# A change to a kernel

A Trainium2 kernel in Tile for eight cores. Each change is traced through the code before it is run; then its result is given, and at the end why.

## The inputs

From the reference program:

~~~python
D_MODEL = 1024
BATCH = 1
SEQ = 512
DEPTH = 2
N_HEADS = 16
HEAD_DIM = D_MODEL // N_HEADS
D_FF = ((8 * D_MODEL // 3 + 127) // 128) * 128
CONV_WIDTH = 3
CHUNK = 64
Q_BLOCK = 128
N_A_LAYERS = DEPTH // 2
N_B_LAYERS = DEPTH - N_A_LAYERS
RMS_EPS = 1e-6
FORGET_BIAS = 3.0
kernel_name = "yoco_stickbreak_fox_convffn"
_drawn_inputs = setup_float32
def setup_float32(seed: int = 0) -> dict:
    key = jax.random.key(0)
    ks = jax.random.split(key, 20)
    D, F, H = D_MODEL, D_FF, N_HEADS
    def w(k, shape, fan_in):
        return jax.random.normal(k, shape, jnp.float32) * fan_in ** -0.5
    def gain(k, shape):
        return 1.0 + 0.1 * jax.random.normal(k, shape, jnp.float32)
    return {
        "x": jax.random.normal(ks[0], (BATCH, SEQ, D), jnp.float32),
        "sb_pre_g": gain(ks[1], (N_A_LAYERS, D)),
        "sb_w_qkv": w(ks[2], (N_A_LAYERS, D, 3 * D), D),
        "sb_w_o": w(ks[3], (N_A_LAYERS, D, D), D),
        "sb_post_g": gain(ks[4], (N_A_LAYERS, D)),
        "kv_norm_g": gain(ks[5], (D,)),
        "w_kvf": w(ks[6], (D, 2 * D + H), D),
        "b_f": FORGET_BIAS + 0.5 * jax.random.normal(ks[7], (H,), jnp.float32),
        "fox_pre_g": gain(ks[8], (N_B_LAYERS, D)),
        "fox_w_q": w(ks[9], (N_B_LAYERS, D, D), D),
        "fox_w_o": w(ks[10], (N_B_LAYERS, D, D), D),
        "fox_post_g": gain(ks[11], (N_B_LAYERS, D)),
        "ffn_pre_g": gain(ks[12], (DEPTH, D)),
        "w_up": w(ks[13], (DEPTH, D, 2 * F), D),
        "conv_w": w(ks[14], (DEPTH, CONV_WIDTH, 2 * F), CONV_WIDTH),
        "conv_b": 0.02 * jax.random.normal(ks[15], (DEPTH, 2 * F), jnp.float32),
        "w_down": w(ks[16], (DEPTH, F, D), F),
        "ffn_post_g": gain(ks[17], (DEPTH, D)),
    }
def setup_float32(seed=0):
    import zlib
    import numpy as np
    out = dict(_drawn_inputs(seed))
    spreads = {}
    factors = {}
    for name, (base, spread) in spreads.items():
        noise = np.random.default_rng([zlib.crc32(name.encode()), seed]).standard_normal(out[name].shape)
        drawn = base * np.exp(spread * noise) if base else spread * noise
        out[name] = __import__('jax').numpy.asarray(drawn.astype(out[name].dtype))
    for name, factor in factors.items():
        out[name] = (out[name] * factor).astype(out[name].dtype)
    return out
def setup_inputs():
    return {k: jnp.asarray(v).astype(jnp.bfloat16) for k, v in setup_float32(0).items()}
~~~

## The kernel

This version passes the check below.

~~~python
from concourse import bass, mybir
BF = mybir.dt.bfloat16
F16 = mybir.dt.float16
F32 = mybir.dt.float32
AF = mybir.ActivationFunctionType
OP = mybir.AluOpType
AX = mybir.AxisListType
D, S, H, HD, F, KD = 1024, 512, 16, 64, 2816, 8
FC = F // 8
EPS = 1e-6
NEG = -1e30
GROUPS = [list(range(8))]
NCH = 2
T = S // NCH
TC = T // 8
MT = [(0, 128), (128, 128), (256, 96)]
I32 = mybir.dt.int32
LNEXP = "natural_log_exp_and_others"
def input_shard_spec():
    return {}
def pack_blocks(c):
    t0, t1 = c * T, (c + 1) * T
    segs = []
    for j in range(t1 // 128):
        lo = max(j * 128, t0)
        segs.append((j, lo - t0, t1 - lo))
    banks = []
    for j, lo, w in segs:
        for b in banks:
            if sum(x[2] for x in b) + w <= 512:
                b.append((j, lo, w))
                break
        else:
            banks.append([(j, lo, w)])
    return banks
def kernel(tc, ins, outs):
    nc = tc.nc
    out = outs[0]
    PE, ACT, DVE, POOL, SP = nc.tensor, nc.scalar, nc.vector, nc.gpsimd, nc.sync
    mm = PE.matmul
    NB = T // 128
    import contextlib
    st = contextlib.ExitStack()
    with st:
        sb = st.enter_context(tc.sbuf_pool(name="sb", bufs=1))
        wk = st.enter_context(tc.sbuf_pool(name="wk", bufs=2))
        psp = st.enter_context(tc.psum_pool(name="psp", bufs=6))
        psx = st.enter_context(tc.psum_pool(name="psx", bufs=2))
        def ps(dt=F32):
            return psp.tile([128, 512 if dt == F32 else 1024], dt, name="ps", tag="ps")
        def aux(dt=F32):
            return psx.tile([128, 512 if dt == F32 else 1024], dt, name="aux", tag="aux")
        def many(name, shape):
            return [sb.tile(shape, BF, name=f"{name}{c}") for c in range(NCH)]
        r_o = [many(f"ro{l}", [128, 8, TC]) for l in range(2)]
        r_x = [many(f"rx{l}", [128, 8, KD, TC]) for l in range(3)]
        r_y = [[many(f"ry{l}{q}", [128, 8, 4 * TC]) for q in range(2)] for l in range(2)]
        r_f = many("rf", [128, 8, D * TC // 128])
        shared = [t[:] for grp in r_o for t in grp]
        shared += [t[:] for a in r_x for t in a]
        shared += [t[:] for a in r_y for b in a for t in b]
        shared += [t[:] for t in r_f]
        cc = st.enter_context(
            tc.collective(replica_groups=GROUPS, shared_outs=shared, sems=len(shared))
        )
        sem_iter = iter(cc.sems)
        def allgather(dst, src):
            s = next(sem_iter)
            cc.remote_dma_broadcast_einops(dst, src, remote_sem=s, repeat="R p f -> S p R f")
            cc.wait_inc(s, 16, acquire=[dst])
        def alltoall(dst, src):
            s = next(sem_iter)
            cc.remote_dma_broadcast_einops(dst, src, remote_sem=s, rearrange="R p S f -> S p R f")
            cc.wait_inc(s, 16, acquire=[dst])
        x = ins["x"]
        xt = [None] * 4
        def load_x(i):
            t = wk.tile([128, D], BF, name=f"xt{i}", tag="k2", bufs=4)
            SP.dma_start(out=t[:], in_=x[0, i * 128:(i + 1) * 128, :])
            xt[i] = t
        def g2(name):
            a = ins[name]
            a = a[:] if len(a.shape) == 1 else a[:, :]
            return a.flatten().rearrange("(k c) -> k c", c=128)
        for i in range(4):
            load_x(i)
        prm0 = sb.tile([8, 128], BF, name="prm0")
        prm = sb.tile([128, 128], BF, name="prm")
        DVE.memset(prm[:], 0.0)
        ACT.dma_start(out=prm0[:], in_=g2("sb_pre_g"))
        pid = SP.partition_id()
        w_qkv = sb.tile([128, KD, 3, 128], BF, name="w_qkv", tag="wq")
        for i in range(3):
            SP.dma_start(out=w_qkv[:, :, i, :],
                         in_=ins["sb_w_qkv"][0, :, bass.ds(pid * 128 + i * D, 128)].rearrange("(k p) f -> p k f", p=128))
        zero = sb.tile([128, 512], BF, name="zero")
        DVE.memset(zero[:], 0.0)
        def warm(n, w=512):
            p = ps()
            for _ in range(n):
                mm(p[:, 0:w], zero[:, 0:128], zero[:, 0:w], start=True, stop=True)
        eps = sb.tile([128, 1], F32, name="eps")
        POOL.memset(eps[:], EPS)
        def const(name, dt, fill, op, other, pattern=-1):
            t = sb.tile([128, 128], dt, name=name)
            POOL.memset(t[:], other)
            if op is not None:
                POOL.affine_select(out=t[:], in_=t[:], compare_op=op, fill=fill, base=0,
                                   pattern=[[pattern, 128]], channel_multiplier=-pattern)
            return t
        ident = const("ident", BF, 1.0, OP.not_equal, 0.0)
        onef = const("onef", F32, None, None, 1.0)
        msb = const("msb", BF, NEG, OP.is_gt, 0.0, 1)
        ntri = const("ntri", F16, 0.0, OP.is_ge, -1.0)
        nones = const("nones", F16, None, None, -1.0)
        ones = const("ones", BF, None, None, 1.0 / D)
        one1 = const("one1", BF, None, None, 1.0)
        mfx = const("mfx", BF, NEG, OP.is_ge, 0.0)
        mfxt = const("mfxt", BF, NEG, OP.is_ge, 0.0, 1)
        tri = const("tri", F32, 0.0, OP.is_ge, 1.0, 1)
        def after(inst, prev, cls=mybir.DependencyClass.NoSync):
            tc.add_manual_dep(inst.ins, prev.ins.name,
                              mybir.DependencyInfo(cls, mybir.DependencyReason.DATA), reason="order")
        class Table:
            load, users = None, []
        def table(name):
            t = ACT.preload_act_table_set(name)
            for u in Table.users + ([Table.load] if Table.load else []):
                after(t, u)
            Table.load, Table.users = t, []
        def act(*a, **k):
            i = ACT.activation(*a, **k)
            after(i, Table.load)
            Table.users.append(i)
            return i
        table("softplus")
        pending = []
        def gate(inst, n=1):
            for _ in range(n):
                if pending:
                    d = pending.pop(0)()
                    if inst is not None:
                        after(d, inst, mybir.DependencyClass.Sync)
        row = 8
        for name in ("sb_post_g", "kv_norm_g", "fox_pre_g", "fox_post_g", "ffn_pre_g", "ffn_post_g"):
            a = g2(name)
            n = a.shape[0]
            SP.dma_start(out=prm[row:row + n, :], in_=a)
            row += n
        assert row == 72
        xo = []
        for c in range(NCH):
            t = sb.tile([TC, D], BF, name=f"xo{c}")
            SP.dma_start(out=t[:], in_=x[0, bass.ds(pid * TC + c * T, TC), :])
            xo.append(t)
        def w_load(name, dst, src):
            pending.append(lambda: SP.dma_start(out=dst, in_=src))
        def load_o(name):
            t = sb.tile([128, KD, D], BF, name="t_" + name, tag="wo")
            for h in range(4):
                w_load(name, t[:, 2 * h:2 * h + 2, :],
                       ins[name][0, h * 256:(h + 1) * 256, :].rearrange("(k p) f -> p k f", p=128))
            return t
        def load_up(l):
            t = sb.tile([128, KD, 2, FC], BF, name=f"w_up{l}")
            for h in range(2):
                for g in range(2):
                    w_load("up", t[:, 4 * h:4 * h + 4, g, :],
                           ins["w_up"][l, h * 512:(h + 1) * 512, bass.ds(pid * FC + g * F, FC)].rearrange(
                               "(k p) f -> p k f", p=128))
            return t
        def load_dn(l):
            t = sb.tile([128, 3, D], BF, name=f"w_dn{l}")
            w = ins["w_down"][l]
            w_load("dn", t[:, 0:2, :], w[bass.ds(pid * FC, 256), :].rearrange("(m p) f -> p m f", m=2))
            w_load("dn", t[0:96, 2, :], w[bass.ds(pid * FC + 256, 96), :])
            return t
        w_o0 = load_o("sb_w_o")
        gate(None, 4)
        cw = ins["conv_w"][:, :, :].rearrange("l t (g f) -> (l t g) f", g=2)
        SP.dma_start(out=prm[72:96, :], in_=cw[:, bass.ds(pid * FC, 256)].rearrange("a (m c) -> a m c", m=2))
        SP.dma_start(out=prm[96:108, 0:96], in_=cw[:, bass.ds(pid * FC + 256, 96)])
        cb = ins["conv_b"][:, :].rearrange("l (g f) -> (l g) f", g=2)
        SP.dma_start(out=prm[108:116, :], in_=cb[:, bass.ds(pid * FC, 256)].rearrange("a (m c) -> a m c", m=2))
        SP.dma_start(out=prm[116:120, 0:96], in_=cb[:, bass.ds(pid * FC + 256, 96)])
        bfb = sb.tile([128, 2], BF, name="bfb")
        SP.dma_start(out=bfb[:], in_=ins["b_f"][bass.ds(pid * 2, 2)].partition_broadcast(128))
        w_up0 = load_up(0)
        gate(None, 4)
        w_dn0 = load_dn(0)
        w_kv = sb.tile([128, KD, 386], BF, name="w_kv", tag="wq")
        for dst, name, off in ((128, "w_kvf", D), (258, "fox_w_q", 0), (0, "w_kvf", 0)):
            a = ins[name] if name == "w_kvf" else ins[name][0]
            w_load("kv", w_kv[:, :, dst:dst + 128],
                   a[:, bass.ds(pid * 128 + off, 128)].rearrange("(k p) f -> p k f", p=128))
        w_load("kv", w_kv[:, :, 256:258],
               ins["w_kvf"][:, bass.ds(pid * 2 + 2 * D, 2)].rearrange("(k p) f -> p k f", p=128))
        w_o1 = load_o("fox_w_o")
        w_up1 = load_up(1)
        w_dn1 = load_dn(1)
        par = sb.tile([128, 128], F32, name="par")
        gpre = sb.tile([128, 8], F32, name="gpre")
        def load_gpre():
            pp = aux(BF)
            PE.transpose(pp[:, 0:8], prm0[:], ident[0:8, 0:8])
            DVE.tensor_copy(gpre[:], pp[:, 0:8])
        def fold_qk(k):
            DVE.tensor_scalar(w_qkv[:, k, 0:2], w_qkv[:, k, 0:2], gpre[:, k:k + 1], None, OP.mult)
        def fold_v():
            for k in range(KD):
                POOL.tensor_scalar(w_qkv[:, k, 2], w_qkv[:, k, 2], gpre[:, k:k + 1], None, OP.mult)
        taps = [sb.tile([128, 3, 2, 3, 128], BF, name=f"taps{l}") for l in range(2)]
        def load_taps(l, eng, prev):
            for m in range(3):
                n = MT[m][1]
                for g in range(2):
                    for t in range(3):
                        after(eng.tensor_scalar(taps[l][0:n, m, g, t, :], ident[0:n, :], tap(l, t, g, m), None, OP.mult),
                              prev)
        def load_par():
            pp = aux(BF)
            PE.transpose(pp[:, 0:128], prm[:], ident[:])
            DVE.tensor_copy(par[:], pp[:, 0:128])
        def gain(r):
            return par[:, r:r + 8].unsqueeze(2).to_broadcast([128, 8, TC])
        def tap(l, t, g, m):
            r = 72 + ((l * 3 + t) * 2 + g) * 2 + m if m < 2 else 96 + (l * 3 + t) * 2 + g
            return par[0:MT[m][1], r:r + 1]
        def cbias(l, g, m):
            r = 108 + (l * 2 + g) * 2 + m if m < 2 else 116 + l * 2 + g
            return par[0:MT[m][1], r:r + 1]
        kv_folds = []
        def fold_kv(n, prev):
            for i in range(len(kv_folds), min(len(kv_folds) + n, 2 * KD)):
                k = i // 2
                lo, hi, row = (0, 258, 16) if i % 2 == 0 else (258, 386, 24)
                d = DVE.tensor_scalar(w_kv[:, k, lo:hi], w_kv[:, k, lo:hi], par[:, row + k:row + k + 1], None, OP.mult)
                after(d, prev)
                kv_folds.append(d)
        def newton_rsqrt(v, n, tg):
            w = wk.tile([128, 4, n], F32, name="nw" + tg)
            y, a = w[:, 0, :], w[:, 1, :]
            DVE.tensor_scalar(y.bitcast(I32), v.bitcast(I32), -0.5, 1597463007.0, OP.mult, OP.add)
            for it in range(2):
                DVE.scalar_tensor_tensor(a, y, -0.5, y, OP.mult, OP.mult)
                DVE.tensor_tensor(a, a, v, OP.mult)
                y2 = w[:, 2 + it, :]
                DVE.scalar_tensor_tensor(y2, a, 1.5, y, OP.add, OP.mult)
                y = y2
            return y
        aT = [sb.tile([128, KD, T], BF, name=f"aT{c}") for c in range(NCH)]
        xs = sb.tile([128, 4], F32, name="xs")
        rbc = sb.tile([128, S], F32, name="rbc")
        def x_sq(i):
            junk = wk.tile([128, D], BF, name="junk", tag="jk")
            if i % 2 == 0:
                ACT.activation(junk[:], xt[i][:], AF.Square, accum_out=xs[:, i:i + 1])
            else:
                DVE.scalar_tensor_tensor(junk[:], xt[i][:], 1.0, xt[i][:], OP.mult, OP.mult,
                                         accum_out=xs[:, i:i + 1])
        def x_tr(i):
            p = ps(BF)
            for k in range(KD):
                PE.transpose(p[:, k * 128:(k + 1) * 128], xt[i][:, k * 128:(k + 1) * 128], ident[:])
            return p
        def x_cp(i, p):
            c, b = i // NB, i % NB
            pv = p[:].rearrange("p (k t) -> p k t", k=KD)
            if i == 0:
                DVE.tensor_copy(aT[c][:, :, b * 128:(b + 1) * 128], pv)
            else:
                ACT.copy(aT[c][:, :, b * 128:(b + 1) * 128], pv)
        def x_newton():
            DVE.tensor_scalar(xs[:], xs[:], 1.0 / D, EPS, OP.mult, OP.add)
            return newton_rsqrt(xs[:], 4, "x")
        def x_bc(c, r):
            p = aux()
            for b in range(NB):
                i = c * NB + b
                dgf = wk.tile([128, 128], F32, name="dgf")
                if c == 0:
                    ACT.mul(dgf[:], ident[:], r[:, i:i + 1])
                else:
                    DVE.tensor_scalar(dgf[:], ident[:], r[:, i:i + 1], None, OP.mult)
                mm(p[:, b * 128:(b + 1) * 128], onef[:], dgf[:], start=True, stop=True)
            ACT.copy(rbc[:, c * T:(c + 1) * T], p[:, 0:T])
        hT = []
        def init_h():
            for c in range(NCH):
                p = aux(BF)
                for k in range(KD):
                    PE.transpose(p[:, k * TC:(k + 1) * TC], xo[c][:, k * 128:(k + 1) * 128], ident[0:TC, 0:TC])
                h = sb.tile([128, KD, TC], F32, name=f"h{c}")
                i = DVE.tensor_copy(h[:], p[:, 0:KD * TC].rearrange("p (k t) -> p k t", k=KD))
                hT.append(h)
            return i
        def proj(name, c, w_of, rhs_of, out_of):
            p = ps()
            for k in range(KD):
                mm(p[:, 0:T], w_of(k), rhs_of(c, k), start=k == 0, stop=k == KD - 1)
            t = sb.tile([128, T], BF, name=f"{name}{c}")
            out_of(t[:], p[:, 0:T])
            return t
        def rhs_a(c, k):
            return aT[c][:, k, :]
        def scaled(c, s):
            def f(o, p):
                DVE.scalar_tensor_tensor(o, p, s, rbc[:, c * T:(c + 1) * T], OP.mult, OP.mult)
            return f
        def v_proj(c, lhs_of, w_of, n, p):
            for b in range(NB):
                for k in range(KD):
                    for lo, hi, lhs in lhs_of(c, b):
                        mm(p[lo:hi, b * n:(b + 1) * n], lhs(k), w_of(k), start=k == 0, stop=k == KD - 1,
                           skip_group_check=True)
            return p
        def sb_scores(c, qT, kT):
            banks = pack_blocks(c)
            where = {}
            z, L = {}, {}
            for bi in reversed(range(len(banks))):
                for h in range(2):
                    hp = slice(h * 64, h * 64 + 64)
                    p = ps()
                    o = 0
                    for (j, lo, w) in banks[bi]:
                        where[j] = (bi, o, lo, w)
                        kc, kj = (j * 128) // T, (j * 128) % T
                        mm(p[:, o:o + w], kT[kc][hp, kj:kj + 128], qT[c][hp, lo:lo + w],
                           start=o == 0, stop=True, skip_group_check=True)
                        if j * 128 >= c * T:
                            mm(p[:, o:o + 128], ident[:], msb[:], start=False, stop=True, skip_group_check=True)
                        o += w
                    lt = wk.tile([128, 512], F16, name=f"L{c}{h}{bi}", bufs=1)
                    act(lt[:, 0:o], p[:, 0:o], AF.Softplus)
                    z[h, bi], L[h, bi] = p, lt
            return banks, where, z, L
        def sb_weights(c, state):
            banks, where, z, L = state
            W = {}
            for bi in reversed(range(len(banks))):
                for h in range(2):
                    p = z[h, bi]
                    o_all = sum(s[2] for s in banks[bi])
                    for (j, lo, w) in banks[bi]:
                        _, o, _, _ = where[j]
                        mm(p[:, o:o + w], ntri[:], L[h, bi][:, o:o + w], start=False, stop=True, skip_group_check=True)
                        for j2, (b2, o2, lo2, w2) in where.items():
                            if j2 > j:
                                mm(p[:, o + lo2 - lo:o + lo2 - lo + w2], nones[:], L[h, b2][:, o2:o2 + w2],
                                   start=False, stop=True, skip_group_check=True)
                    wt = wk.tile([128, 512], BF, name=f"W{c}{h}{bi}", tag="w1", bufs=8)
                    act(wt[:, 0:o_all], p[:, 0:o_all], AF.Exp)
                    W[h, bi] = wt
            return where, W
        def sb_values(c, state, vT):
            where, W = state
            po = aux()
            js = sorted(where)
            for j in js:
                for h in range(2):
                    hp = slice(h * 64, h * 64 + 64)
                    bi, o, lo, w = where[j]
                    vc, vj = (j * 128) // T, j % NB
                    mm(po[hp, lo:lo + w], vT[vc][:, vj, hp], W[h, bi][:, o:o + w],
                       start=j == 0, stop=j == js[-1], skip_group_check=True)
            o_sb = wk.tile([128, T], BF, name="o_sb")
            i = DVE.tensor_copy(o_sb[:], po[:, 0:T])
            return o_sb, i
        FB = sb.tile([128, 2, S], F32, name="FB")
        Fcol = sb.tile([128, S // 128, 2], F32, name="Fcol")
        def forget(c, pv):
            f = wk.tile([128, NB, 2], F32, name="f")
            DVE.tensor_tensor(f[:], pv[:, 0:NB * 130].rearrange("p (b f) -> p b f", f=130)[:, :, 128:130],
                              bfb[:].unsqueeze(1).to_broadcast([128, NB, 2]), OP.add)
            e = wk.tile([128, NB, 2], F32, name="e")
            ACT.activation(e[:], f[:], AF.Abs)
            act(e[:], e[:], AF.Exp, scale=-1.0)
            act(e[:], e[:], AF.Ln, bias=1.0)
            nl = wk.tile([128, NB, 2], F32, name="nl")
            DVE.scalar_tensor_tensor(nl[:], f[:], 0.0, e[:], OP.min, OP.subtract)
            p = ps()
            for b in range(NB):
                for h in range(2):
                    t = wk.tile([128, 128], F32, name="trn", bufs=4)
                    DVE.tensor_scalar(t[:], tri[:], nl[:, b, h:h + 1], -1.0, OP.mult, OP.mult)
                    mm(p[:, (b * 2 + h) * 128:(b * 2 + h + 1) * 128], onef[:], t[:], start=True, stop=True)
            pc = ps()
            DVE.tensor_scalar(nl[:], nl[:], -1.0, None, OP.mult)
            for b in range(NB):
                mm(pc[:, b * 2:b * 2 + 2], tri[:], nl[:, b, :], start=True, stop=True)
            for b in range(NB):
                j = c * NB + b
                pb = p[:, b * 256:(b + 1) * 256].rearrange("p (h t) -> p h t", h=2)
                o = FB[:, :, j * 128:(j + 1) * 128]
                if j == 0:
                    DVE.tensor_copy(o, pb)
                    DVE.tensor_copy(Fcol[:, j, :], pc[:, b * 2:b * 2 + 2])
                else:
                    carry = FB[:, :, j * 128 - 1:j * 128]
                    DVE.tensor_tensor(o, pb, carry.to_broadcast([128, 2, 128]), OP.add)
                    DVE.tensor_tensor(Fcol[:, j, :], pc[:, b * 2:b * 2 + 2], FB[:, :, j * 128 - 1], OP.add)
        def fox(c, qT, kT, vT, mid=lambda: None):
            mx = wk.tile([128, 2, NB], F32, name="mx")
            dgs = {}
            for h in range(2):
                hp = slice(h * 64, h * 64 + 64)
                for b in range(NB):
                    w = (c * NB + b + 1) * 128
                    p = ps()
                    for kc in range(c + 1):
                        n = min(T, w - kc * T)
                        mm(p[:, kc * T:kc * T + n], qT[c][hp, b * 128:(b + 1) * 128], kT[kc][hp, 0:n],
                           start=kc == 0, stop=True, skip_group_check=True)
                    mm(p[:, w - 128:w], ident[:], mfx[:], start=False, stop=True, skip_group_check=True)
                    lg = wk.tile([128, 512], F32, name="lg", tag="jk")
                    DVE.tensor_tensor_reduce(lg[:, 0:w], p[:, 0:w], FB[:, h, 0:w], 1.0, -3e38, OP.add, OP.max,
                                             mx[:, h, b:b + 1])
                    dg = wk.tile([128, 128], BF, name="dg", bufs=4)
                    DVE.tensor_scalar(dg[:], ident[:], mx[:, h, b:b + 1], -1.0, OP.mult, OP.mult)
                    dgs[h, b] = dg
            filled = mid()
            zs = {}
            banks = pack_blocks(c)
            for h in range(2):
                hp = slice(h * 64, h * 64 + 64)
                for bi, bank in enumerate(banks):
                    p = zs[h, bi] = ps()
                    o = 0
                    for (j, lo, w) in bank:
                        kc, kj = (j * 128) // T, (j * 128) % T
                        mm(p[:, o:o + w], kT[kc][hp, kj:kj + 128], qT[c][hp, lo:lo + w],
                           start=o == 0, stop=True, skip_group_check=True)
                        if j * 128 >= c * T:
                            mm(p[:, o:o + 128], ident[:], mfxt[:], start=False, stop=True, skip_group_check=True)
                        o += w
            return banks, zs, dgs, filled
        def fox_add(c, state, h):
            banks, zs, dgs, _ = state
            for bi, bank in enumerate(banks):
                p = zs[h, bi]
                o = 0
                for (j, lo, w) in bank:
                    for b in range(lo // 128, NB):
                        oo = o + b * 128 - lo
                        mm(p[:, oo:oo + 128], one1[:], dgs[h, b][:], start=False, stop=True,
                           skip_group_check=True)
                    o += w
            W = {}
            for bi, bank in enumerate(banks):
                o = 0
                for (j, lo, w) in bank:
                    wt = wk.tile([128, 512], BF, name="Wf", tag="w1", bufs=8)
                    act(wt[:, lo:T], zs[h, bi][:, o:o + w], AF.Exp, bias=Fcol[:, j, h:h + 1])
                    W[j] = (wt, lo)
                    o += w
            return W
        def fox_pv(c, W, h, vT, po, sm):
            n_s = (c + 1) * NB
            hp = slice(h * 64, h * 64 + 64)
            for j, (wt, lo) in W.items():
                vc, vj = (j * 128) // T, j % NB
                mm(po[hp, lo:T], vT[vc][:, vj, hp], wt[:, lo:T], start=j == 0, stop=j == n_s - 1,
                   skip_group_check=True)
                mm(sm[hp, lo:T], one1[:, 0:64], wt[:, lo:T], start=j == 0, stop=j == n_s - 1,
                   skip_group_check=True)
        def fox_end(po, sm):
            rc = wk.tile([128, 2, T], F32, name="rc", bufs=1)
            act(rc[:, 0, :], sm[:, 0:T], AF.Ln)
            act(rc[:, 1, :], rc[:, 0, :], AF.Exp, scale=-1.0)
            o_sb = wk.tile([128, T], BF, name="o_sb")
            i = DVE.tensor_tensor(o_sb[:], po[:, 0:T], rc[:, 1, :], OP.mult)
            return o_sb, i
        def sumsq(src3, tagp):
            sq = wk.tile([128, KD, TC], BF, name="sq" + tagp)
            i = ACT.activation(sq[:], src3, AF.Square)
            p = aux()
            for k in range(KD):
                mm(p[:, 0:TC], ones[:], sq[:, k, :], start=k == 0, stop=k == KD - 1)
            return p, i
        def rstd(p, tagp, ln):
            v = wk.tile([128, TC], F32, name="v" + tagp)
            if ln:
                act(v[:], p[:, 0:TC], AF.Ln, bias=eps[:])
                y = wk.tile([128, TC], F32, name="e" + tagp)
                act(y[:], v[:], AF.Exp, scale=-0.5)
                y = y[:]
            else:
                DVE.tensor_scalar(v[:], p[:, 0:TC], EPS, None, OP.add)
                y = newton_rsqrt(v[:], TC, tagp)
            return y.unsqueeze(1).to_broadcast([128, KD, TC])
        class Close:
            def __init__(self, c, y):
                self.c = c
                self.y3 = y[:, 0:KD * TC].rearrange("p (k t) -> p k t", k=KD)
            def ss(self):
                self.p, self.first = sumsq(self.y3, "y")
            def add(self, post_row, ln, last=False):
                c = self.c
                yg = wk.tile([128, KD, TC], F32, name="yg")
                DVE.tensor_tensor(yg[:], self.y3, gain(post_row), OP.mult)
                r = rstd(self.p, "y", ln)
                DVE.tensor_tensor(yg[:], yg[:], r, OP.mult)
                if last:
                    hb = wk.tile([128, KD, TC], BF, name="hb")
                    DVE.tensor_tensor(hb[:], hT[c][:], yg[:], OP.add)
                    return hb
                DVE.tensor_tensor(hT[c][:], hT[c][:], yg[:], OP.add)
                self.p, _ = sumsq(hT[c][:], "h")
            def send(self, l, pre_row, ln):
                c = self.c
                hg = hT[c]
                if pre_row is not None:
                    hg = wk.tile([128, KD, TC], F32, name="hg")
                    DVE.tensor_tensor(hg[:], hT[c][:], gain(pre_row), OP.mult)
                r = rstd(self.p, "h", ln)
                a = wk.tile([128, KD, TC], BF, name="a")
                i = DVE.tensor_tensor(a[:], hg[:], r, OP.mult)
                allgather(r_x[l][c][:].rearrange("p r k t -> p r (k t)"), a[:].rearrange("p k t -> p (k t)"))
                return i
        def rhs_x(l):
            return lambda c, k: r_x[l][c][:, :, k, :]
        def lhs_x(l):
            n = 128 // TC
            return lambda c, b: [(r * TC, (r + 1) * TC, lambda k, r=r: r_x[l][c][:, b * n + r, k, :])
                                 for r in range(n)]
        def send_o(l, c, o_sb):
            alltoall(r_o[l][c][:], o_sb[:].rearrange("p (s t) -> p s t", s=8))
        def out_proj(l, c, w_o):
            y = aux()
            for d in range(KD):
                for k in range(KD):
                    mm(y[:, d * TC:(d + 1) * TC], w_o[:, k, d * 128:(d + 1) * 128], r_o[l][c][:, k, :],
                       start=k == 0, stop=k == KD - 1)
            return y
        hs = [sb.tile([128, 2, 2 + S], BF, name=f"hs{m}") for m in range(3)]
        for m in range(3):
            DVE.memset(hs[m][:, :, 0:2], 0.0)
        class Ffn:
            def __init__(self, l, c, rx, w_up, w_dn):
                self.l, self.c, self.rx, self.w_up, self.w_dn = l, c, rx, w_up, w_dn
                self.sg = []
            def up(self, m, gs=(0, 1)):
                c = self.c
                off, n = MT[m]
                if gs[0] == 0:
                    self.pu = ps()
                p = self.pu
                lo = 2 + c * T
                for g in gs:
                    for k in range(KD):
                        mm(p[0:n, g * T:(g + 1) * T], self.w_up[:, k, g, off:off + n], self.rx(c, k),
                           start=k == 0, stop=k == KD - 1, skip_group_check=True)
                if gs[-1] == 1:
                    ACT.copy(hs[m][0:n, 0, lo:lo + T], p[0:n, 0:T])
                    DVE.tensor_copy(hs[m][0:n, 1, lo:lo + T], p[0:n, T:2 * T])
            def conv(self, m):
                l, c = self.l, self.c
                n = MT[m][1]
                p = ps()
                for g in range(2):
                    for t in range(3):
                        mm(p[0:n, g * T:(g + 1) * T], taps[l][0:n, m, g, t, 0:n],
                           hs[m][0:n, g, c * T + t:c * T + t + T], start=t == 0, stop=t == 2, skip_group_check=True)
                G = wk.tile([128, T], BF, name="G")
                act(G[0:n, :], p[0:n, 0:T], AF.Gelu_apprx_tanh, bias=cbias(l, 0, m))
                s_g = wk.tile([128, T], BF, name="s_g", bufs=6)
                self.last = DVE.scalar_tensor_tensor(s_g[0:n, :], p[0:n, T:2 * T], cbias(l, 1, m), G[0:n, :], OP.add, OP.mult)
                self.sg.append(s_g)
            def down(self, q):
                yp = wk.tile([128, 8, 4, TC], BF, name="yp", tag="k2", bufs=4)
                pp = [ps(), ps()]
                def part(d2, ms):
                    for dd in range(2):
                        d = q * 4 + d2 * 2 + dd
                        for m in ms:
                            n = MT[m][1]
                            mm(pp[d2][:, dd * T:(dd + 1) * T], self.w_dn[0:n, m, d * 128:(d + 1) * 128],
                               self.sg[m][0:n, :], start=m == 0 and dd == 0, stop=m == 2, skip_group_check=True)
                part(0, (0, 1))
                part(1, (0, 1))
                for d2 in range(2):
                    part(d2, (2,))
                    src = pp[d2][:, 0:2 * T].rearrange("p (d s t) -> p s d t", d=2, s=8)
                    dst = yp[:, :, d2 * 2:d2 * 2 + 2, :]
                    if d2 == 0:
                        ACT.copy(dst, src)
                    else:
                        self.last = DVE.tensor_copy(dst, src)
                alltoall(r_y[self.l][q][self.c][:], yp[:].rearrange("p s d t -> p s (d t)"))
            def vsum(self):
                y = wk.tile([128, KD * TC], F32, name="ysum", bufs=1)
                H = 4 * TC
                for q in range(2):
                    a = r_y[self.l][q][self.c]
                    t = wk.tile([128, 4, H], F32, name="ytree", bufs=1)
                    DVE.tensor_tensor(t[:], a[:, 0:4, :], a[:, 4:8, :], OP.add)
                    DVE.tensor_tensor(t[:, 0:2, :], t[:, 0:2, :], t[:, 2:4, :], OP.add)
                    DVE.tensor_tensor(y[:, q * H:(q + 1) * H], t[:, 0, :], t[:, 1, :], OP.add)
                return y
            def sum(self):
                y = aux()
                for q in range(2):
                    for r in range(8):
                        mm(y[:, q * 4 * TC:(q + 1) * 4 * TC], ident[:], r_y[self.l][q][self.c][:, r, :],
                           start=r == 0, stop=r == 7, skip_group_check=True)
                return y
        def finish(c, hb, hold=None):
            G2 = 128 // TC
            W = D // G2
            p = ps(BF)
            for k in range(KD):
                g, kk = k // (KD // G2), k % (KD // G2)
                PE.transpose(p[g * TC:(g + 1) * TC, kk * 128:(kk + 1) * 128], hb[:, k, :], ident[:])
            o = wk.tile([128, W], BF, name="o_fin")
            DVE.tensor_copy(o[:], p[:, 0:W])
            allgather(r_f[c][:], o[:])
            for g in range(G2):
                d = SP.dma_start(
                    out=out[0, c * T:(c + 1) * T, g * W:(g + 1) * W].rearrange("(r t) f -> t r f", r=8),
                    in_=r_f[c][g * TC:(g + 1) * TC, :, :])
                if hold is not None:
                    after(d, hold, mybir.DependencyClass.Sync)
        A, B = range(2)
        EPE, EACT, EDVE = mybir.EngineType.PE, mybir.EngineType.Activation, mybir.EngineType.DVE
        qT, kT, vT, state = [], [], [], []
        with tc.manual_schedule(engines={EPE, EDVE, EACT}):
            warm(3)
            load_gpre()
            tr = [x_tr(i) for i in range(4)]
            warm(7)
            x_sq(0)
            x_sq(1)
            x_sq(2)
            x_cp(0, tr[0])
            x_cp(1, tr[1])
            x_sq(3)
            x_cp(3, tr[3])
            x_cp(2, tr[2])
            r0 = x_newton()
            x_bc(A, r0)
            for k in range(KD):
                fold_qk(k)
            fold_v()
        ctx = contextlib.ExitStack()
        ctx.enter_context(tc.manual_schedule(engines={EPE}))
        for c in (A, B):
            qT.append(proj("q0", c, lambda k: w_qkv[:, k, 0, :], rhs_a, scaled(c, HD ** -0.5)))
            kT.append(proj("k0", c, lambda k: w_qkv[:, k, 1, :], rhs_a, scaled(c, 1.0)))
            if c == A:
                x_bc(B, r0)
            state.append(sb_scores(c, qT, kT))
        def l0_v(c):
            p = v_proj(c, lambda c, b: [(0, 128, lambda k: aT[c][:, k, b * 128:(b + 1) * 128])],
                       lambda k: w_qkv[:, k, 2, :], 128, aux())
            t = sb.tile([128, NB, 128], BF, name=f"v0{c}")
            for b in range(NB):
                j = c * NB + b
                DVE.tensor_scalar(t[:, b, :], p[:, b * 128:(b + 1) * 128], r0[:, j:j + 1], None, OP.mult)
            vT.append(t)
        l0_v(A)
        table(LNEXP)
        wA = sb_weights(A, state[A])
        l0_v(B)
        o_sb, i = sb_values(A, wA, vT)
        send_o(0, A, o_sb)
        wB = sb_weights(B, state[B])
        load_par()
        load_taps(0, DVE, init_h())
        o_sb, i = sb_values(B, wB, vT)
        send_o(0, B, o_sb)
        ca = Close(A, out_proj(0, A, w_o0))
        gate(i, 2)
        ca.ss()
        cb = Close(B, out_proj(0, B, w_o0))
        ca.add(8, True)
        cb.ss()
        warm(3)
        ca.send(0, 40, True)
        cb.add(8, True)
        warm(1)
        i = cb.send(0, 40, True)
        gate(i, 8)
        table("gelu_apprx_tanh_and_others")
        fa, fb = [Ffn(0, c, rhs_x(0), w_up0, w_dn0) for c in (A, B)]
        fa.up(0)
        fa.up(1)
        fa.conv(0)
        fa.up(2)
        fa.conv(1)
        fold_kv(3, fa.last)
        fb.up(0, (0,))
        fa.conv(2)
        fold_kv(4, fa.last)
        fa.down(0)
        fold_kv(4, fa.last)
        fa.down(1)
        fold_kv(5, fa.last)
        fb.up(0, (1,))
        fb.up(1)
        ca = Close(A, fa.vsum())
        fb.conv(0)
        fb.up(2, (0,))
        ca.ss()
        fb.up(2, (1,))
        fb.conv(1)
        ca.add(56, False)
        fb.conv(2)
        ca.send(1, None, False)
        fb.down(0)
        fb.down(1)
        table(LNEXP)
        qT, kT, vT, fx = [], [], [], []
        def l1_v(c):
            p = v_proj(c, lhs_x(1), lambda k: w_kv[:, k, 128:258], 130, ps())
            t = sb.tile([128, NB, 128], BF, name=f"v1{c}")
            vT.append(t)
            return p
        def l1_q(c):
            qT.append(proj("q1", c, lambda k: w_kv[:, k, 258:386], rhs_x(1), lambda o, p: ACT.mul(o, p, HD ** -0.5)))
        def l1_k(c):
            kT.append(proj("k1", c, lambda k: w_kv[:, k, 0:128], rhs_x(1), lambda o, p: ACT.copy(o, p)))
        def l1_f(c, p):
            forget(c, p)
            DVE.tensor_copy(vT[c][:], p[:, 0:NB * 130].rearrange("p (b f) -> p b f", f=130)[:, :, 0:128])
        p = l1_v(A)
        l1_q(A)
        l1_k(A)
        cb = Close(B, fb.sum())
        l1_f(A, p)
        cb.ss()
        cb.add(56, True)
        gate(cb.send(1, None, True), 2)
        fx.append(fox(A, qT, kT, vT))
        W = [fox_add(A, fx[A], h) for h in range(2)]
        warm(2)
        po, sm = aux(), aux()
        for h in range(2):
            fox_pv(A, W[h], h, vT, po, sm)
        o_sb, i = fox_end(po, sm)
        send_o(1, A, o_sb)
        load_taps(1, POOL, i)
        p = l1_v(B)
        l1_q(B)
        l1_k(B)
        l1_f(B, p)
        fx.append(fox(B, qT, kT, vT, lambda: out_proj(1, A, w_o1)))
        ca = Close(A, fx[B][3])
        ca.ss()
        gate(ca.first, 6)
        W = [fox_add(B, fx[B], h) for h in range(2)]
        ca.add(32, True)
        po, sm = aux(), aux()
        fox_pv(B, W[0], 0, vT, po, sm)
        fox_pv(B, W[1], 1, vT, po, sm)
        o_sb, i = fox_end(po, sm)
        send_o(1, B, o_sb)
        ca.send(2, 48, True)
        fa, fb = [Ffn(1, c, rhs_x(2), w_up1, w_dn1) for c in (A, B)]
        fa.up(0)
        cb = Close(B, out_proj(1, B, w_o1))
        fa.up(1, (0,))
        cb.ss()
        fa.up(1, (1,))
        cb.add(32, True)
        fa.up(2)
        cb.send(2, 48, True)
        table("gelu_apprx_tanh_and_others")
        fa.conv(0)
        fa.conv(1)
        fa.conv(2)
        fa.down(0)
        fa.down(1)
        fb.up(0)
        fb.up(1)
        fb.conv(0)
        fb.up(2)
        fb.conv(1)
        ca = Close(A, fa.vsum())
        ca.ss()
        ra = ca.add(64, False, last=True)
        fb.conv(2)
        finish(A, ra)
        fb.down(0)
        fb.down(1)
        table(LNEXP)
        cb = Close(B, fb.sum())
        cb.ss()
        finish(B, cb.add(64, True, last=True))
        ctx.close()
~~~

## The check

Each version is built for the chip and then run in the instruction-level simulator with its race detector on. The run must end, and the outputs must be finite and agree with the reference within bounds. A version can fail by a data race, a semaphore race, a deadlock, NaN or inf, wrong values, a read of memory that it has not written, or a refusal by the build. The simulator fills memory that was never written with NaN and refuses most reads of bytes that still belong to an earlier tile. Tile gives a tile its slot at its first write; tiles of one tag take their slots in the order in which the code first writes them, while other ready work may be reordered; a deadlock over slots is found when the kernel is built.

## Change 1, to the kernel above

~~~diff
--- before.py
+++ after.py
@@ -175,14 +175,14 @@
             w_load("dn", t[:, 0:2, :], w[bass.ds(pid * FC, 256), :].rearrange("(m p) f -> p m f", m=2))
             w_load("dn", t[0:96, 2, :], w[bass.ds(pid * FC + 256, 96), :])
             return t
-        w_o0 = load_o("sb_w_o")
-        gate(None, 4)
         cw = ins["conv_w"][:, :, :].rearrange("l t (g f) -> (l t g) f", g=2)
         SP.dma_start(out=prm[72:96, :], in_=cw[:, bass.ds(pid * FC, 256)].rearrange("a (m c) -> a m c", m=2))
         SP.dma_start(out=prm[96:108, 0:96], in_=cw[:, bass.ds(pid * FC + 256, 96)])
         cb = ins["conv_b"][:, :].rearrange("l (g f) -> (l g) f", g=2)
         SP.dma_start(out=prm[108:116, :], in_=cb[:, bass.ds(pid * FC, 256)].rearrange("a (m c) -> a m c", m=2))
         SP.dma_start(out=prm[116:120, 0:96], in_=cb[:, bass.ds(pid * FC + 256, 96)])
+        w_o0 = load_o("sb_w_o")
+        gate(None, 4)
         bfb = sb.tile([128, 2], BF, name="bfb")
         SP.dma_start(out=bfb[:], in_=ins["b_f"][bass.ds(pid * 2, 2)].partition_broadcast(128))
         w_up0 = load_up(0)
@@ -220,7 +220,7 @@
         def load_par():
             pp = aux(BF)
             PE.transpose(pp[:, 0:128], prm[:], ident[:])
-            DVE.tensor_copy(par[:], pp[:, 0:128])
+            return DVE.tensor_copy(par[:], pp[:, 0:128])
         def gain(r):
             return par[:, r:r + 8].unsqueeze(2).to_broadcast([128, 8, TC])
         def tap(l, t, g, m):
@@ -471,13 +471,14 @@
             o_sb = wk.tile([128, T], BF, name="o_sb")
             i = DVE.tensor_tensor(o_sb[:], po[:, 0:T], rc[:, 1, :], OP.mult)
             return o_sb, i
-        def sumsq(src3, tagp):
+        def square(src3, tagp):
             sq = wk.tile([128, KD, TC], BF, name="sq" + tagp)
-            i = ACT.activation(sq[:], src3, AF.Square)
+            return sq, ACT.activation(sq[:], src3, AF.Square)
+        def sumsq(sq):
             p = aux()
             for k in range(KD):
                 mm(p[:, 0:TC], ones[:], sq[:, k, :], start=k == 0, stop=k == KD - 1)
-            return p, i
+            return p
         def rstd(p, tagp, ln):
             v = wk.tile([128, TC], F32, name="v" + tagp)
             if ln:
@@ -493,8 +494,9 @@
             def __init__(self, c, y):
                 self.c = c
                 self.y3 = y[:, 0:KD * TC].rearrange("p (k t) -> p k t", k=KD)
+                self.sq, self.first = square(self.y3, "y")
             def ss(self):
-                self.p, self.first = sumsq(self.y3, "y")
+                self.p = sumsq(self.sq)
             def add(self, post_row, ln, last=False):
                 c = self.c
                 yg = wk.tile([128, KD, TC], F32, name="yg")
@@ -506,7 +508,7 @@
                     DVE.tensor_tensor(hb[:], hT[c][:], yg[:], OP.add)
                     return hb
                 DVE.tensor_tensor(hT[c][:], hT[c][:], yg[:], OP.add)
-                self.p, _ = sumsq(hT[c][:], "h")
+                self.sq, _ = square(hT[c][:], "h")
             def send(self, l, pre_row, ln):
                 c = self.c
                 hg = hT[c]
@@ -644,12 +646,6 @@
             fold_v()
         ctx = contextlib.ExitStack()
         ctx.enter_context(tc.manual_schedule(engines={EPE}))
-        for c in (A, B):
-            qT.append(proj("q0", c, lambda k: w_qkv[:, k, 0, :], rhs_a, scaled(c, HD ** -0.5)))
-            kT.append(proj("k0", c, lambda k: w_qkv[:, k, 1, :], rhs_a, scaled(c, 1.0)))
-            if c == A:
-                x_bc(B, r0)
-            state.append(sb_scores(c, qT, kT))
         def l0_v(c):
             p = v_proj(c, lambda c, b: [(0, 128, lambda k: aT[c][:, k, b * 128:(b + 1) * 128])],
                        lambda k: w_qkv[:, k, 2, :], 128, aux())
@@ -658,27 +654,37 @@
                 j = c * NB + b
                 DVE.tensor_scalar(t[:, b, :], p[:, b * 128:(b + 1) * 128], r0[:, j:j + 1], None, OP.mult)
             vT.append(t)
+        for c in (A, B):
+            qT.append(proj("q0", c, lambda k: w_qkv[:, k, 0, :], rhs_a, scaled(c, HD ** -0.5)))
+            kT.append(proj("k0", c, lambda k: w_qkv[:, k, 1, :], rhs_a, scaled(c, 1.0)))
+            if c == A:
+                x_bc(B, r0)
+            state.append(sb_scores(c, qT, kT))
         l0_v(A)
+        i = load_par()
         table(LNEXP)
         wA = sb_weights(A, state[A])
         l0_v(B)
+        load_taps(0, DVE, i)
         o_sb, i = sb_values(A, wA, vT)
         send_o(0, A, o_sb)
         wB = sb_weights(B, state[B])
-        load_par()
-        load_taps(0, DVE, init_h())
+        init_h()
         o_sb, i = sb_values(B, wB, vT)
         send_o(0, B, o_sb)
         ca = Close(A, out_proj(0, A, w_o0))
         gate(i, 2)
         ca.ss()
+        ca.add(8, True)
+        warm(3)
         cb = Close(B, out_proj(0, B, w_o0))
-        ca.add(8, True)
         cb.ss()
-        warm(3)
+        ca.ss()
         ca.send(0, 40, True)
         cb.add(8, True)
-        warm(1)
+        warm(4)
+        cb.ss()
+        warm(2)
         i = cb.send(0, 40, True)
         gate(i, 8)
         table("gelu_apprx_tanh_and_others")
@@ -698,14 +704,14 @@
         fold_kv(5, fa.last)
         fb.up(0, (1,))
         fb.up(1)
-        ca = Close(A, fa.vsum())
+        ca = Close(A, fa.sum())
         fb.conv(0)
-        fb.up(2, (0,))
         ca.ss()
-        fb.up(2, (1,))
+        ca.add(56, False)
+        fb.up(2)
         fb.conv(1)
-        ca.add(56, False)
         fb.conv(2)
+        ca.ss()
         ca.send(1, None, False)
         fb.down(0)
         fb.down(1)
@@ -730,8 +736,10 @@
         l1_f(A, p)
         cb.ss()
         cb.add(56, True)
-        gate(cb.send(1, None, True), 2)
-        fx.append(fox(A, qT, kT, vT))
+        def mid():
+            cb.ss()
+            gate(cb.send(1, None, True), 2)
+        fx.append(fox(A, qT, kT, vT, mid))
         W = [fox_add(A, fx[A], h) for h in range(2)]
         warm(2)
         po, sm = aux(), aux()
@@ -746,24 +754,27 @@
         l1_f(B, p)
         fx.append(fox(B, qT, kT, vT, lambda: out_proj(1, A, w_o1)))
         ca = Close(A, fx[B][3])
+        gate(ca.first, 6)
         ca.ss()
-        gate(ca.first, 6)
+        ca.add(32, True)
         W = [fox_add(B, fx[B], h) for h in range(2)]
-        ca.add(32, True)
         po, sm = aux(), aux()
         fox_pv(B, W[0], 0, vT, po, sm)
+        ca.ss()
+        ca.send(2, 48, True)
         fox_pv(B, W[1], 1, vT, po, sm)
         o_sb, i = fox_end(po, sm)
         send_o(1, B, o_sb)
-        ca.send(2, 48, True)
         fa, fb = [Ffn(1, c, rhs_x(2), w_up1, w_dn1) for c in (A, B)]
+        warm(4)
         fa.up(0)
         cb = Close(B, out_proj(1, B, w_o1))
         fa.up(1, (0,))
         cb.ss()
+        cb.add(32, True)
         fa.up(1, (1,))
-        cb.add(32, True)
         fa.up(2)
+        cb.ss()
         cb.send(2, 48, True)
         table("gelu_apprx_tanh_and_others")
         fa.conv(0)
@@ -777,11 +788,11 @@
         fb.up(2)
         fb.conv(1)
         ca = Close(A, fa.vsum())
+        fb.conv(2)
         ca.ss()
         ra = ca.add(64, False, last=True)
-        fb.conv(2)
+        fb.down(0)
         finish(A, ra)
-        fb.down(0)
         fb.down(1)
         table(LNEXP)
         cb = Close(B, fb.sum())
~~~

### Trace

1. Hunks in order.
 - The `w_o0` load and its `gate(None, 4)` move below the conv parameter DMAs into `prm`.
 - `load_par` returns its DVE copy.
 - `sumsq` splits into `square` (ACT, tile `sq` in `wk`, two slots) and `sumsq(sq)` (PE, one `aux` bank).
 - `Close.__init__` now issues the first square. `add` ends with only the square of `hT`, so a second `ss()` must form the bank that `send` reads.
 - `l0_v` moves up as a definition. `load_par` and `load_taps(0, ...)` move earlier, and `init_h()` stands alone.
 - Layer 0's closing sequence is reordered, with more `warm` calls.
 - `fa.sum()` replaces `fa.vsum()` in layer 0, using one `aux` bank.
 - `cb.ss` and `cb.send` go into a `mid` passed to `fox(A, ...)`.
 - In layer 1's B attention, `ca.add`, `ca.ss` and `ca.send` move, two of them between the two `fox_pv` calls.
 - The last FFN part reorders `conv(2)`, `ss`, `down(0)` and `finish`.

2. DMA order. Does a lambda in `pending` go to a different gate? At the moved `gate(None, 4)` the list holds only the four `w_o0` pieces. After it come 4 (up0, gated at once), then 2 dn0, 4 kv, 4 o1, 4 up1, 2 dn1, making 16. The gates take 2, 8, 2 and 6; the last finds exactly 4. Every weight is still loaded. `prm` is written by the memset and the DMAs before `load_par` is traced, so the transpose depends on all of them.

3. Early `load_par`. `par` is written by `DVE.tensor_copy(par[:], pp[:, 0:128])`, traced before `load_taps` reads `tap(...)`. `after(..., i)` names a DVE copy and adds only a NoSync edge; the data edge through `par` is tracked by Tile. `i` is then rebound by `sb_values`, which `gate(i, 2)` expects. Each bank of `l0_v(A)`, `load_par` and `l0_v(B)` is released by a DVE read that needs no later PE work. The six `ps` banks held here are 2 (A: widths 256+128, one bank per head) and 4 (B: 256+256 and 256+128, two per head); `load_par` uses `aux`, so it adds none.

4. Does every `send` have a bank from the second `ss()`? Layer 0: A has `ca.ss()` before `ca.send(0, ...)`, B has `cb.ss()` before `cb.send(0, ...)`. Later: A before `send(1, ...)`, B inside `mid`, A between the `fox_pv` calls, B before `cb.send(2, ...)`. The two `last=True` closes have one `ss` and no send. No stale `self.p` is used.

5. Aux slots in the layer 0 close, `psx` having `bufs=2`. yA and pA take both. `ca.add` reads both through ACT and DVE, which frees them without further PE work. yB and pB follow. The next `ca.ss()` needs a third bank while yB and pB may be open. They are freed by `cb.add`: the `Ln` read of pB, the square and the `yg` multiply of yB. Those lines come later in the code, but only EPE is in the manual schedule here, and `cb.add` needs no PE instruction after `cb.ss()`. ACT and DVE can therefore run them while PE stands at `ca.ss()`. That wait ends.

6. `fa.sum()`. It writes columns 0:128 for q=0 and 128:256 for q=1 (4*TC = 128). The group of q=0 has ended when q=1 starts, so the bit clearing of a start over the whole bank, as the Trainium skill's page on PSUM describes it, loses no partial sum. `wait_inc(s, 16, acquire=[dst])` covers `r_y`. The reader `Close.y3` takes columns 0:256, all written.

7. `mid` in `fox(A)`. The bank of `fb.sum` and that of the first `cb.ss` are freed by `cb.add`. The `cb.ss` in `mid` takes one bank, freed by `send`'s `Ln`. `po` and `sm` are first written after it. No PE instruction behind them is needed for a release, so this place closes.

8. Layer 1, B attention, in PE order:
 - `fox(B, ..., lambda: out_proj(1, A, w_o1))` writes y, an `aux` bank.
 - `ca.ss()` writes p, the second `aux` bank.
 - `ca.add(32, True)` on ACT and DVE frees both.
 - `po, sm = aux(), aux()` names two tiles; slots come at first write.
 - `fox_pv(B, W[0], 0, vT, po, sm)`: its first trip, j=0, issues `mm(po[hp, lo:T], ...)` and then `mm(sm[hp, lo:T], ...)`. Both slots of `psx` are now taken by `po` and `sm`.
 - `ca.ss()`: `p = aux()` and `mm(p[:, 0:TC], ones[:], ...)`, a third tile of tag `aux`.
 - `fox_pv(B, W[1], 1, vT, po, sm)` writes partitions 64:128 of `po` and `sm`.
 - `fox_end(po, sm)` reads `sm[:, 0:T]` and `po[:, 0:T]`, the last accessors.

9. Can the third tile get a slot? A release of `po` depends on all its accessors, including the matmuls of `fox_pv(B, W[1], ...)` and the DVE multiply in `fox_end`. The same holds for `sm`, with the `Ln` read of `fox_end`. The matmuls with h=1 stand on PE behind `ca.ss()`, and `ctx.enter_context(tc.manual_schedule(engines={EPE}))` keeps PE in written order until `ctx.close()`.

10. The loop is closed: the `ca.ss()` matmul needs a slot; a slot needs `fox_end`; `fox_end` needs the h=1 matmuls; those need PE to get past `ca.ss()`. Could some other `aux` bank be free? The pool has `psx ... bufs=2`, and `ps` tiles come from another pool. Could `po` or `sm` be first written after p? No: their first writes are in the h=0 call, ahead of `ca.ss()` in both tag order and PE order.

11. Comparison with step 5: there the bank's readers needed only ACT and DVE, here they need PE itself. Before the change, `ca.add` with its sum of squares came ahead of `po, sm = aux(), aux()`, so that bank was taken before the pair and freed by `send` without waiting on the pair.

12. The remaining places. After `send_o(1, B, ...)`, `warm(4)` uses one `ps` bank and reads only `zero`. `cb`'s y, p and second p are separated by `cb.add`, as in step 5. In the tail, `finish(A, ra)` after `fb.down(0)` takes a `ps` bank, not `aux`, and the collective semaphores are drawn in the same trace order on all cores. No fault shows there.

13. Weighing. No space, shape or operand rule is broken by the changed lines, and no wrong read was found. The cycle of steps 8 to 10 follows from the fixed PE order and two `aux` slots, so it holds on every schedule and needs no chance ordering. As slot deadlocks are found when the kernel is built, nothing in the simulator would come before it. The forecast is a deadlock at the `ca.ss()` between the two `fox_pv` calls of B.

Verdict before the run: it deadlocks (chance of passing: 3 in 100).

### Result

The version deadlocked.

~~~text
concourse.bass_interp.DeadlockException: Deadlock detected!
Tile aux_1704 (needed by I-1705, InstMatmult from kernel.py::480) is waiting for a slot of tag 'aux' (without tag= or offset=, a tile's tag is its name) of pool 'psx' (bufs=2); all of that tag's slots are held by aux_1694, aux_1695.
If the tiles on a line above must be live at the same time, raise bufs= for their tag or give some of them another tag.
Core 0, ins I-1706, InstMatmult from kernel.py::480 deadlocked waiting for instruction I-1705, InstMatmult from kernel.py::480 to start in instruction I-1706
Core 0, ins I-1707, InstMatmult from kernel.py::480 deadlocked waiting for instruction I-1706, InstMatmult from kernel.py::480 to start in instruction I-1707
Core 0, ins I-1716, InstActivation from kernel.py::132 deadlocked waiting for instruction I-1712, InstMatmult from kernel.py::480 to complete in instruction I-1716
Core 0, ins I-1718, InstActivation from kernel.py::132 deadlocked waiting for instruction I-1716, InstActivation from kernel.py::132 to complete in instruction I-1718
Core 0, ins I-1720, InstTensorTensor from kernel.py::520 deadlocked waiting for instruction I-1718, InstActivatio
~~~

## Trying a fix

Steps 8 to 10 found it: `aux_1704` is the tile of the second `ca.ss()`, and the holders `aux_1694` and `aux_1695` are `po` and `sm`. A repair must supply that sum a bank outside `psx`. The `ps` pool has one, which keeps the interleaving.

~~~diff
--- before.py
+++ after.py
@@ -475,6 +475,6 @@
             sq = wk.tile([128, KD, TC], BF, name="sq" + tagp)
             return sq, ACT.activation(sq[:], src3, AF.Square)
-        def sumsq(sq):
-            p = aux()
+        def sumsq(sq, bank):
+            p = bank()
             for k in range(KD):
                 mm(p[:, 0:TC], ones[:], sq[:, k, :], start=k == 0, stop=k == KD - 1)
@@ -496,6 +496,6 @@
                 self.y3 = y[:, 0:KD * TC].rearrange("p (k t) -> p k t", k=KD)
                 self.sq, self.first = square(self.y3, "y")
-            def ss(self):
-                self.p = sumsq(self.sq)
+            def ss(self, bank=aux):
+                self.p = sumsq(self.sq, bank)
             def add(self, post_row, ln, last=False):
                 c = self.c
@@ -761,5 +761,5 @@
         po, sm = aux(), aux()
         fox_pv(B, W[0], 0, vT, po, sm)
-        ca.ss()
+        ca.ss(ps)
         ca.send(2, 48, True)
         fox_pv(B, W[1], 1, vT, po, sm)
~~~

The score banks of B hold four of the six `ps` slots, and their `Exp` readers need only matmuls already issued. The maximum pass's banks are freed by DVE. The sum therefore gets a slot, PE reaches the h=1 matmuls, and `send`'s `Ln` frees the bank. PSUM space stays at eight banks. The remaining risk is a race or another slot cycle later in the reordered tail; the trace found none there. Chance of passing: 88 in 100.

The patched version passed the check.

The pass confirms that the `psp` bank breaks the slot cycle; the patched version was not run on a chip. The patch cures the fault, keeps the sum between the two `fox_pv` calls and gives up one `ps` slot until the `Ln` of `send`. "A repair must supply that sum a bank outside `psx`" is too strong: by the code, taking `po` and `sm` from `ps()`, or `ca.ss()` ahead of the first `fox_pv`, would also open the cycle.

## Why change 1 failed

The rule is in the code and in the message: a tile waits for a slot of its tag, and a slot comes back only after the last accessor of its tile. With PE held in written order and every slot of the tag held, at least one of the holders must be released without any PE instruction written behind the waiting one. The passing kernel was protected because `ca.add` took this bank ahead of `po` and `sm`, and the `Ln` of `send` freed it without a later matmul.

On a chip. The build stops while the instructions are being ordered, so no program exists and nothing reaches a chip.

The trace in hindsight. The forecast before the first run was right, and steps 8 to 10 decided it.

Step 5 is false in one detail: it says yB and pB are "freed by `cb.add`: the `Ln` read of pB, the square and the `yg` multiply of yB". The square of yB is issued in `Close.__init__`; only the `Ln` and the multiply are in `cb.add`. Its conclusion stands.

The patched version moves only the bank of one sum, so its pass bears out the rest of the change as the check sees it, including the doubts closed in steps 2 to 7 and 12. The pair of A stays in `psx` there, so step 7 is tested as it was traced.

To carry over. When the first write of a tile is moved on an engine with a fixed order, count the tag's slots held at the new place. If all are held, check that at least one of them is released without an instruction that this engine has to run after that write.
